# A change to a kernel

A Trainium2 kernel in raw Bass. Each change is traced through the code before it is run; then its result is given, and at the end why.

## The inputs

From the reference program:

~~~python
D_MODEL = 1024
BATCH = 1
SEQ = 1024
DEPTH = 2
SSD_HEADS = 8
SSD_HEAD_DIM = 64
SSD_GROUPS = 2
SSD_STATE = 128
SSD_CONV = 5
SSD_CHUNK = 128
SSD_INNER = SSD_HEADS * SSD_HEAD_DIM
SSD_XBC = SSD_INNER + 2 * SSD_GROUPS * SSD_STATE
GMLP_GROUPS = 4
GMLP_GROUP_DIM = 64
GMLP_WIDTH = GMLP_GROUPS * GMLP_GROUP_DIM
GMLP_CHUNK = 128
ATTN_HEADS = 4
ATTN_HEAD_DIM = 64
ATTN_WIDTH = ATTN_HEADS * ATTN_HEAD_DIM
ATTN_WINDOWS = (128, 512, 2048)
ATTN_DILATIONS = (1, 4, 16)
REL_BUCKETS = 32
REL_MAX_DISTANCE = 1024
MIX_WIDTH = SSD_INNER + GMLP_WIDTH + ATTN_WIDTH
IN_WIDTHS = (SSD_XBC, SSD_INNER, 2 * SSD_HEADS, GMLP_WIDTH, GMLP_WIDTH, ATTN_WIDTH, ATTN_WIDTH, ATTN_WIDTH)
IN_WIDTH = SSD_XBC + SSD_INNER + 2 * SSD_HEADS + 2 * GMLP_WIDTH + 3 * ATTN_WIDTH
FFN_DIM = 2816
FFN_CONV = 3
NORM_EPS = 1e-6
NEG_INF = -1e30
kernel_name = 'hybrid_ssd_gmlp_dilated_attn_encoder'
_drawn_inputs = setup_inputs
def setup_inputs(seed: int = 0) -> dict:
    key = jax.random.key(seed)
    ks = jax.random.split(key, 24)
    nrm = lambda k, shape, scale: jax.random.normal(k, shape, jnp.float32) * scale
    dt0 = jnp.exp(jax.random.uniform(ks[5], (DEPTH, 2, SSD_HEADS), jnp.float32,
                                     math.log(1e-3), math.log(1e-1)))
    return {
        'x': nrm(ks[0], (BATCH, SEQ, D_MODEL), 1.0),
        'mix_norm_gain': 1.0 + nrm(ks[1], (DEPTH, D_MODEL), 0.02),
        'w_in': nrm(ks[2], (DEPTH, D_MODEL, IN_WIDTH), D_MODEL ** -0.5),
        'ssd_conv_w': nrm(ks[3], (DEPTH, SSD_CONV, SSD_XBC), SSD_CONV ** -0.5),
        'ssd_conv_b': nrm(ks[4], (DEPTH, SSD_XBC), 0.02),
        'ssd_dt_bias': dt0 + jnp.log(-jnp.expm1(-dt0)),
        'ssd_a_log': jnp.log(jax.random.uniform(ks[6], (DEPTH, 2, SSD_HEADS), jnp.float32, 1.0, 16.0)),
        'ssd_d': 1.0 + nrm(ks[7], (DEPTH, SSD_HEADS), 0.02),
        'ssd_out_gain': 1.0 + nrm(ks[8], (DEPTH, SSD_INNER), 0.02),
        'gmlp_v_gain': 1.0 + nrm(ks[9], (DEPTH, GMLP_WIDTH), 0.02),
        'gmlp_w_s': nrm(ks[10], (DEPTH, GMLP_GROUPS, GMLP_CHUNK, GMLP_CHUNK), GMLP_CHUNK ** -0.5),
        'gmlp_b_s': 1.0 + nrm(ks[11], (DEPTH, GMLP_GROUPS, GMLP_CHUNK), 0.02),
        'attn_q_gain': 1.0 + nrm(ks[12], (DEPTH, ATTN_HEAD_DIM), 0.02),
        'attn_k_gain': 1.0 + nrm(ks[13], (DEPTH, ATTN_HEAD_DIM), 0.02),
        'rel_bias_table': nrm(ks[14], (REL_BUCKETS, ATTN_HEADS), 0.2),
        'w_out': nrm(ks[15], (DEPTH, MIX_WIDTH, D_MODEL), MIX_WIDTH ** -0.5),
        'ffn_norm_gain': 1.0 + nrm(ks[16], (DEPTH, D_MODEL), 0.02),
        'ffn_w_up': nrm(ks[17], (DEPTH, D_MODEL, 2 * FFN_DIM), D_MODEL ** -0.5),
        'ffn_conv_w': nrm(ks[18], (DEPTH, FFN_CONV, 2 * FFN_DIM), FFN_CONV ** -0.5),
        'ffn_conv_b': nrm(ks[19], (DEPTH, 2 * FFN_DIM), 0.02),
        'ffn_w_down': nrm(ks[20], (DEPTH, FFN_DIM, D_MODEL), FFN_DIM ** -0.5),
    }
def setup_inputs(seed=0):
    import zlib
    import numpy as np
    out = dict(_drawn_inputs(seed))
    spreads = {}
    factors = {'ssd_d': 7.777,
     'ssd_out_gain': 3.649,
     'gmlp_v_gain': 7.428,
     'gmlp_b_s': 7.479,
     'attn_q_gain': 8.0,
     'attn_k_gain': 8.0,
     'rel_bias_table': 4.821,
     'ffn_norm_gain': 3.344,
     'ffn_conv_b': 3.377}
    for name, (base, spread) in spreads.items():
        noise = np.random.default_rng([zlib.crc32(name.encode()), seed]).standard_normal(out[name].shape)
        drawn = base * np.exp(spread * noise) if base else spread * noise
        out[name] = __import__('jax').numpy.asarray(drawn.astype(out[name].dtype))
    for name, factor in factors.items():
        out[name] = (out[name] * factor).astype(out[name].dtype)
    return out
~~~

## The kernel

This version passes the check below. Parts that the changes do not touch are left out, as marked.

~~~python
import concourse.bass as bass
from concourse import mybir
from contextlib import ExitStack
import numpy as np
F32 = mybir.dt.float32
F32R = mybir.dt.float32r
ALU = mybir.AluOpType
ACT = mybir.ActivationFunctionType
AX = mybir.AxisListType
P = 128
DEPTH, SEQ, DM = 2, 1024, 1024
KT = DM // P
NT = SEQ // P
HALF = 512
HEADS, HD, GROUPS, STATE = 8, 64, 2, 128
INNER = HEADS * HD
XBC_T = (INNER + 2 * GROUPS * STATE) // P
CONV = 5
GG, GW = 4, 256
AH_, AD, AW = 4, 64, 256
FFN = 2816
FT = FFN // P
UC = 256
NG = FFN // UC
XBC_U = XBC_T * P // UC
QKV_U, TOK_U = 3, 4
# ... lines 27 to 29 left out
SLOTS = 2
EPS = 1e-6
NBUCK = 32
STEPS = NT * AH_
A_XBC = QKV_U * NT
A_TOK = A_XBC + 2 * XBC_T
A_UP = A_TOK + TOK_U * NT
A_FILLS = A_UP + 8 * NG
A_BANK = ([0, 1, 2, 5, 3, 4, 6, 0] + [(1, 2, 0)[i % 3] for i in range(2 * NT)]
          + [i % 2 for i in range(2 * XBC_T + TOK_U * NT)])
B_FILLS = 4 * OUT_U + 16 * NG
BF = 2 * KT
W_ORDER = [(dt, th) for dt in range(4) for th in range(2)] + [(dt, th) for th in range(2) for dt in range(4, KT)]
T_ORDER = [(dt, th) for th in range(2) for dt in range(KT)]
# ... lines 44 to 47 left out
    for i, (_, th) in enumerate(norm_order(n)):
        if th in seen:
# ... lines 50 to 70 left out
        self.eng, self.sem, self.per = eng, sem, per_pass
# ... lines 72 to 79 left out
def trunk(nc, xT, wst, params, consts, onehot, lnrow, table, outT):
    xspill = nc.dram_tensor("xspill", (P, KT, SEQ), F32, kind="Internal").ap()
    xbc_d = nc.dram_tensor("xbc_d", (NT, P, XBC_T, P), F32, kind="Internal").ap()
# ... lines 83 to 87 left out
    with ExitStack() as ctx:
        top = [-(-nc.sbuf_base // 32) * 32]
        def place(name, shape, at=None, dt=F32):
            size = 4 * int(np.prod(shape[1:]))
            if at is None:
                at = top[0]
                top[0] += -(-size // 32) * 32
            return nc.alloc_sbuf_tensor_at(name, shape, dt, offset=at)
        RAW = place("RAW", [P, 2, 1024])
        WH = place("WH", [P, SLOTS, 2048], dt=F32R)
# ... lines 98 to 115 stand in the diff
        EA = place("EA", [P, 16])
        VSS = place("VSS", [P, NT])
        VR = place("VR", [P, NT])
        YSS = place("YSS", [P, NT, 2])
# ... lines 120 to 125 stand in the diff
        QGN = place("QGN", [P, 1])
        ident, tri_f, tri_b, ones = (CST[:, i * P:(i + 1) * P] for i in range(4))
# ... lines 128 to 134 left out
        x_at = top[0]
        top[0] += KT * SEQ * 4
        X = place("X", [P, KT, SEQ], x_at)
# ... lines 138 to 143 stand in the diff
        SQ = place("SQ", [P, 4, HALF], u_at + 24576)
        HF = place("HF", [P, 4, HALF], u_at + 32768)
        ROW = place("ROW", [AH_, 2 * SEQ], u_at + 40992)
# ... lines 147 to 164 stand in the diff
        JUNK = place("JUNK", [P, GROUPS, 256], u_at + 16384)
# ... lines 166 to 172 stand in the diff
        CVG = place("CVG", [P, 2, SEQ], u_at + 24608)
        CVV = place("CVV", [P, 2, SEQ], u_at + 32800)
# ... lines 175 to 193 left out
        PS = ctx.enter_context(nc.psum_tensor("PS", [P, 8, HALF], F32))
        def sem(name):
            return ctx.enter_context(nc.semaphore(name))
# ... lines 197 to 201 left out
        a_full, a_free, b_full, b_free = sem("a_full"), sem("a_free"), sem("b_full"), sem("b_free")
# ... lines 203 to 207 left out
        wdt_ready, pad_zero = sem("wdt_ready"), sem("pad_zero")
# ... lines 209 to 212 left out
        gv_done, vinv_ready, vr_ready, v_step = sem("gv_done"), sem("vinv_ready"), sem("vr_ready"), sem("v_step")
        dtf_full, dtf_ready = sem("dtf_full"), sem("dtf_ready")
# ... lines 215 to 221 stand in the diff
            sem("ra_t_full"), sem("ra_bst"), sem("ra_xw"), sem("ra_s_full"), sem("ra_done"), sem("ra_step"))
        ast_ready, t_full, bst_ready, xs_ready = sem("ast_ready"), sem("t_full"), sem("bst_ready"), sem("xs_ready")
# ... lines 224 to 229 left out
        qsq_ready, qinv_ready, st_done = sem("qsq_ready"), sem("qinv_ready"), sem("st_done")
        qr_ready, qn_ready, qt_full, qt_ready, q_step = (
# ... lines 232 to 237 stand in the diff
        yn_ready, yt_full, yh_ready, yl_ready = sem("yn_ready"), sem("yt_full"), sem("yh_ready"), sem("yl_ready")
# ... lines 239 to 241 left out
        def settle(eng):
            eng.sem_inc(settled, 1)
        def bank(b, n=1):
            return PS[:, b, :] if n == 1 else PS[:, b:b + n, :].rearrange("p a b -> p (a b)")
        def half(th):
            return slice(th * HALF, (th + 1) * HALF)
        def own(h):
# ... lines 249 to 254 stand in the diff
                def unit(u):
                    for hf in range(2):
                        sp.wait_ge(w_ready, (l * UNITS + u) * 2 + hf + 1)
                        sp.dma_start(RAW[:, hf, :], wst[l * UNITS + u, hf]).then_inc(raw_full[hf], 16)
                if last - first == 1:
# ... lines 260 to 264 left out
            sp.dma_start(CST[:], consts[:, :]).then_inc(cst_in, 16)
            for i in range(4):
                k, th = slice(i % 2 * 4, i % 2 * 4 + 4), i // 2
                sp.dma_start(X[:, k, half(th)], xT[:, k, half(th)]).then_inc(x_in[i], 16)
            def toe(l, j):
                i, h = divmod(j, AH_)
                if j < 2:
                    sp.wait_ge(qt_full, l * 4 + 2)
                else:
                    sp.wait_ge(lg_ready, l * STEPS + j - 1)
# ... lines 275 to 277 left out
            def gates(l, c):
                sp.wait_ge(zg_used, l * NT + c + 1)
                sp.dma_start(ZG[:, c % 2], tok_d[0:4, :, c, :].rearrange("u p n -> p u n")
                             ).then_inc(zg_full[c % 2], 16)
            for l in range(DEPTH):
                if l == 0:
                    weights(l, 0, 4)
                    sp.wait_ge(row_sb, 1)
                    sp.dma_start(row_d[:, :], ROW[:]).then_inc(row_out, 16)
                    sp.wait_ge(row_out, 16)
# ... lines 288 to 291 left out
                    sp.wait_ge(toe_out, 16 * AH_)
# ... lines 293 to 301 left out
                for par in range(2):
                    sp.wait_ge(xbc_out[par], (l + 1) * 16 * (XBC_T // 2))
# ... lines 304 to 312 stand in the diff
                            settle(sp)
                        sp.wait_ge(av_done, (l + 1) * STEPS)
# ... lines 315 to 321 stand in the diff
                sp.wait_ge(yn_ready, (l + 1) * NT)
                sp.wait_ge(yt_full, 2 + (l + 1) * NT)
                sp.dma_start(X[:], xspill[:, :, :]).then_inc(x_back, 16)
                weights(l, 14, UNITS)
            sp.wait_ge(b_free, BF + 4 + DEPTH * B_FILLS)
            sp.dma_start(outT[:, :, :], X[:]).then_inc(y_out, 16)
            sp.wait_ge(y_out, 16)
        @block.gpsimd
        def _(pool):
            pool.sem_inc(w_ready, 2)
            with pool.Fori(0, DEPTH * UNITS // SLOTS) as r:
                for s in range(SLOTS):
                    for hf in range(2):
                        n = (r * SLOTS + s) * 2 + hf
                        pool.wait_ge(raw_full[hf], 16 * (r * SLOTS + s + 1))
                        if hf == 0:
                            pool.wait_ge(w_used, r * SLOTS + s + 1)
# ... lines 339 to 342 left out
                        nc.gpsimd.tensor_tensor(WL[:, s, hf * 1024:(hf + 1) * 1024], RAW[:, hf, :],
                                                hi.bitcast(F32), ALU.subtract).then_inc(w_ready, 1)
        @block.tensor
        def _(pe):
# ... lines 347 to 400 left out
            def tokens_part(s, t, k, b, release=False):
                tok, cols = slice(t * P, (t + 1) * P), slice(k * UC, (k + 1) * UC)
# ... lines 403 to 444 left out
            for l in range(DEPTH):
                a0, b0 = l * A_FILLS, l * B_FILLS
# ... lines 447 to 500 left out
                for f in range(2 * XBC_T):
                    if f in between:
                        between[f]()
                    u, (ct, th) = QKV_U + f // 4, divmod(f % 4, 2)
                    if f % 4 == 0:
                        unit_ready(l, u)
                    bank_ready(a0, A_XBC + f)
                    columns_tile(u, u % SLOTS, ct, th, A_BANK[A_XBC + f], f % 4 == 0).then_inc(a_full, 1)
# ... lines 509 to 520 stand in the diff
                    pe.wait_ge(pr_ready, sb + j + 1)
                    if sb + j:
                        pe.wait_ge(pta_ready, sb + j)
                        pe.wait_ge(ptd_ready, sb + j)
                    for t in range(NT):
                        last = nc.tensor.transpose(PS[:, 4 + t // 4, (t % 4) * P:(t % 4 + 1) * P],
                                                   LG[:, j % 2, t * P:(t + 1) * P], ident)
# ... lines 528 to 542 stand in the diff
                scores(0)
                for j in range(STEPS):
# ... lines 545 to 547 left out
                    tokens_tile(a0, A_TOK + j, u, t)
                    if j + 1 < STEPS:
                        scores(j + 1)
# ... lines 551 to 565 stand in the diff
                    pe.wait_ge(ra_bst, n + 1)
                    pe.wait_ge(ra_xw, n + 1)
                    if not first:
                        pe.wait_ge(ra_done, n)
                    for g in range(GROUPS):
                        last = nc.tensor.matmul(PS[:, 2 + 3 * par, g * 256:(g + 1) * 256],
# ... lines 572 to 589 stand in the diff
                    ra_state(i - 1, 1 - par)
# ... lines 591 to 593 left out
                def chunk_turn(i2, par):
# ... lines 595 to 615 left out
                def chunk(i2, par, end):
# ... lines 617 to 620 left out
                    for d in range(2):
                        for g in range(GROUPS):
                            cols = slice(g * 256, (g + 1) * 256)
# ... lines 624 to 635 left out
                    pe.sem_inc(xbs_used, 1)
# ... lines 637 to 639 left out
                    for g in range(GROUPS):
                        last = nc.tensor.matmul(PS[:, 7, g * 256:(g + 1) * 256], BC[:, 0, g, :],
# ... lines 642 to 648 stand in the diff
                        sums(n + 1, 1)
                    pe.wait_ge(xs_ready, n + 1)
                    pe.wait_ge(chunk_done, 1 + n)
                    for g in range(GROUPS):
                        pe.wait_ge(w_masked, 2 + n * 2 + g + 1)
                        for h in range(4):
                            e = g * 4 + h
# ... lines 656 to 662 stand in the diff
                for c in range(NT):
                    chunk(c // 2, c % 2, c == NT - 1)
                pe.wait_ge(yz_ready, 2 + (l + 1) * NT)
                for c in range(NT):
                    n, par = l * NT + c, c % 2
                    pe.wait_ge(yl_ready, 1 + n)
                    for k in (4, 5, 6, 7, 0, 1, 2, 3):
# ... lines 670 to 676 stand in the diff
                n = 2 * l + 1
                for i, (dt, th) in enumerate(W_ORDER):
                    u, ct = divmod(dt, 2)
                    s = (IN_U + u) % SLOTS
# ... lines 681 to 687 left out
                def up(g, unit, s, part):
                    columns_unit(l, unit, s, a0 + A_UP + g * 8 + part * 4, True)
                def down(g, unit, s, spread=False):
                    unit_ready(l, unit)
                    pe.wait_ge(act_ready, 1 + (l * NG + g) * 2 + 2)
                    n0 = b0 + 4 * OUT_U + g * 16
                    for i, (dt, th) in enumerate(T_ORDER):
                        if spread and i == 10:
                            norm_spread(2 * l + 2, 0)
                        if spread and i == 13:
                            norm_back(2 * l + 2, 0)
                        tok = half(th)
                        pe.wait_ge(b_free, BF + n0 + i + 1)
                        for k in range(2):
                            last = mm3(bank(4 + i % 4), wtile(s, k * 1024 + dt * P),
                                       (AHI[:, k, tok], ALO[:, k, tok]), k == 0, k == 1,
                                       w_used if i == k == 0 else None)
                        last.then_inc(b_full, 1)
# ... lines 706 to 718 stand in the diff
            A = nc.scalar.activation
            def squares(n, b_value, first, end):
                for i in range(first, end):
# ... lines 722 to 732 left out
                    A(to, X[:, dt, half(th)], ACT.Square).then_inc(sq_ready, 1)
            def root(n, th):
                act.wait_ge(inv_ready, 2 * n + th + 1)
                A(IR[:, th], MS[:, th], ACT.Sqrt).then_inc(rs_ready, 1)
            def high_norm(n, th, first, end):
                for k in range(first, end):
                    i = (2 * n + th) * KT + k
                    act.wait_ge(hf_ready, i + 1)
# ... lines 741 to 747 stand in the diff
                high_norm(0, 0, 0, 4)
# ... lines 749 to 787 left out
            for l in range(DEPTH):
                a0, b0 = l * A_FILLS, l * B_FILLS
# ... lines 790 to 827 left out
                def tap(ti):
# ... lines 829 to 833 left out
                    act.wait_ge(a_free, 4 + a0 + A_XBC + 2 * ti + 2)
                    if ti >= 2:
                        act.wait_ge(xbc_out[ti % 2], 16 * (l * (XBC_T // 2) + ti // 2))
# ... lines 837 to 839 left out
                def silu_out(ti):
                    act.wait_ge(conv_done, l * XBC_T + ti + 1)
                    A(CV[:, ti % 2, :], CV[:, ti % 2, :], ACT.Silu).then_inc(silu_done, 1)
                    act.wait_ge(silu_done, l * XBC_T + ti + 1)
                    act.dma_start(xbc_d[:, :, ti, :].rearrange("c p n -> p c n"),
                                  CV[:, ti % 2, :].rearrange("p (c n) -> p c n", c=NT)).then_inc(xbc_out[ti % 2], 16)
                def softplus():
# ... lines 847 to 850 left out
                    A(SPL[:], SPL[:], ACT.Ln, bias=1.0).then_inc(sp_ready, 1)
                def decays():
                    act.wait_ge(acs_ready, l + 1)
                    A(LDT[:], U[:], ACT.Ln)
                    A(EACS[:], ACS[:], ACT.Exp)
                    A(CDEC[:], CDEC[:], ACT.Exp)
                    step.then(A(DEC[:], DEC[:], ACT.Exp))
# ... lines 858 to 863 stand in the diff
                act.wait_ge(dtf_full, l + 1)
                A(DTF[:], PS[0:32, 2:4, :].rearrange("p a b -> p (a b)"), ACT.Copy).then_inc(dtf_ready, 1)
# ... lines 866 to 880 left out
                sb = l * STEPS
                def exps(j):
                    i, h = divmod(j, AH_)
                    act.wait_ge(lg_ready, sb + j + 1)
                    A(LG[:, j % 2, :], LG[:, j % 2, :], ACT.Exp, scale=-1.0, bias=MN[:, h:h + 1],
# ... lines 886 to 894 stand in the diff
                        if q < 2:
                            act.wait_ge(xbc_out[q], 16 * (l + 1) * (XBC_T // 2))
                        else:
                            act.wait_ge(tok_out[q % 2], 16 * (l * 4 + q // 2))
                    act.wait_ge(a_full, a0 + A_TOK + j + 1)
                    A(ST[:, q % 2, t, :], PS[:, A_BANK[A_TOK + j], 0:UC], ACT.Copy).then_inc(a_free, 1)
                def gate(q):
                    act.wait_ge(a_free, 4 + a0 + A_TOK + 4 * q + 4)
                    A(ST[:, q % 2], ST[:, q % 2], ACT.Silu if q < 4 else ACT.Gelu_apprx_tanh).then_inc(st_done, 1)
# ... lines 904 to 906 left out
                    if q >= 6:
                        for t in range(4):
# ... lines 909 to 911 left out
                            A(GSQ[:], ST[:, q % 2, t, :], ACT.Square, accum_out=VSS[:, n:n + 1]).then_inc(gv_done, 1)
# ... lines 913 to 921 stand in the diff
                        gate(j // 4)
                for i in range(NT):
                    n, par = l * NT + i, i % 2
                    act.wait_ge(ra_t_full, n + 1)
                    A(BSTA[:, par, :], PS[:, 1 + 3 * par, 0:GROUPS * STATE], ACT.Copy).then_inc(ra_bst, 1)
                    if i == 3:
                        act.wait_ge(vinv_ready, l + 1)
                        A(VR[:], VSS[:], ACT.Sqrt).then_inc(vr_ready, 1)
# ... lines 930 to 938 left out
                for c in range(NT):
                    n, par = l * NT + c, c % 2
                    act.wait_ge(ab_full, 1 + n * 4)
                    A(AST[:], DTA[:, c, :], ACT.Copy).then_inc(ast_ready, 1)
                    act.wait_ge(t_full, n + 1)
                    act.wait_ge(yz_ready, n + 1)
                    A(XS[:, par], bank(0), ACT.Copy).then_inc(xs_ready, 1)
# ... lines 946 to 971 left out
                with act.Fori(0, NG) as g:
                    n = l * NG + g
                    af = a0 + A_UP + g * 8
                    def take(x):
                        part, ct = divmod(x, 2)
                        act.wait_ge(f_conv, 1 + n * 4 + max(x - 1, 0))
                        for th in range(2):
                            f = 2 * x + th
                            act.wait_ge(a_full, af + f + 1)
                            A(FPAD[:, x % 2, 1 + th * HALF:1 + (th + 1) * HALF], bank(f % 4), ACT.Copy
                              ).then_inc(a_free, 1)
                        act.wait_ge(a_free, 4 + af + 2 * x + 2)
                        if part:
                            act.wait_ge(act_ready, 1 + n * 2)
                        at = PAR["ffn_conv"][0] + (part * FT + ct) * 4
                        A((CVG, CVV)[part][:, ct, :], FPAD[:, x % 2, 1:1 + SEQ], ACT.Identity,
                          scale=PARM[:, bass.ds(g * 8 + at + 1, 1)], bias=PARM[:, bass.ds(g * 8 + at + 3, 1)]
                          ).then_inc(f_tap, 1)
# ... lines 990 to 1006 left out
        def _(dve):
            TT, STT, TS = nc.vector.tensor_tensor, nc.vector.scalar_tensor_tensor, nc.vector.tensor_scalar
# ... lines 1009 to 1098 left out
            dve.sem_inc(xbs_used, 2)
            dve.sem_inc(zg_used, 2)
            for l in range(DEPTH):
                a0, b0 = l * A_FILLS, l * B_FILLS
                if l == 0:
                    first_norm()
                    dve.sem_inc(b_free, BF)
# ... lines 1106 to 1124 stand in the diff
                        h = f % 2 * 2 + x
                        dve.wait_ge(qh_ready, l * 2 * AH_ + 2 * f + x + 1)
                        STT(lo[own(h), h // 2, :], bank(6, 2)[own(h)], gain[own(h)],
                            hi[own(h), h, :].bitcast(F32), ALU.mult, ALU.subtract).then_inc(qt_ready, 1)
                step = Steps(dve, q_step, 4)
                step.begin(l)
                for m in range(2):
                    dve.wait_ge(qsq_ready, l * 2 + m + 1)
                    step.then(nc.vector.reduce_sum(QSS[:, m], JUNK8[:].rearrange("p t (h e) -> p (t h) e", e=AD), AX.X))
# ... lines 1134 to 1145 stand in the diff
                cstep.begin(l)
                def conv5(ti):
                    dve.wait_ge(tap_done, l * XBC_T + ti + 1)
                    for n, j in enumerate((0, 1, 3, 4)):
                        ins = STT(CV[:, ti % 2, :], PAD[:, ti % 2, j:j + SEQ],
# ... lines 1151 to 1160 left out
                TT(U[:], U[:], raw[:, :, 16:32], ALU.add).then_inc(u_ready, 1)
# ... lines 1162 to 1175 left out
                TT(DEC[:], tot, ACS[:], ALU.subtract).then_inc(acs_ready, 1)
# ... lines 1177 to 1180 left out
                TT(NACS[:], LDT[:], ACS[:], ALU.subtract).then_inc(ldt_ready, 1)
                for ti in range(3, XBC_T - 1):
                    conv5(ti)
                sb = l * STEPS
                def logits(j):
                    h = j % AH_
                    dve.wait_ge(s_full, sb + j + 1)
                    dve.wait_ge(toe_full[j % 2], 16 * (l * (STEPS // 2) + j // 2 + 1))
                    if j >= 2:
                        dve.wait_ge(pt_full, sb + j - 1)
                    else:
                        dve.wait_ge(conv_done, (l + 1) * XBC_T - 1 + j)
                    settle(dve)
                    nc.vector.tensor_tensor_reduce(
                        out=LG[:, j % 2, :], in0=bank(2, 2), in1=TOE[:, j % 2, :],
# ... lines 1196 to 1233 stand in the diff
                    dve.wait_ge(gv_done, (l + 1) * NT)
                    step.then(TS(VSS[:], VSS[:], 1.0 / GW, EPS, ALU.mult, ALU.add))
# ... lines 1236 to 1317 left out
                def normalise(c):
# ... lines 1319 to 1321 left out
                    for g in range(GROUPS):
                        cols = slice(g * 256, (g + 1) * 256)
# ... lines 1324 to 1326 left out
                def low_part(c):
                    dve.wait_ge(yh_ready, 1 + l * NT + c + 1)
                    cols = slice(c * P, (c + 1) * P)
                    TT(HL[:, :, cols], bank(2 * (c % 2), 2).rearrange("p (k n) -> p k n", k=KT),
                       HH[:, :, cols].bitcast(F32), ALU.subtract).then_inc(yl_ready, 1)
# ... lines 1332 to 1339 left out
                def add(i, n0, order=T_ORDER):
# ... lines 1341 to 1343 left out
                    TT(x, bank(4 + i % 4), x, ALU.add).then_inc(b_free, 1)
                dve.wait_ge(x_back, 16 * (l + 1))
                ffn_norm(2 * l + 1, lambda i: add(i, b0, W_ORDER))
                dve.wait_ge(h_ready, (2 * l + 2) * 2 * KT)
                for x in range(2):
# ... lines 1349 to 1355 stand in the diff
                    n = l * NG + g
# ... lines 1357 to 1412 left out
def weight_stream(w_in, w_out, w_up, w_down):
    def cols(w, a):
        return w[:, a:a + UC].reshape(2, 4, P, UC).transpose(0, 2, 1, 3).reshape(2, P, 1024)
    def rows(w, a):
# ... lines 1417 to 1420 left out
        after = dt0 + 16
# ... lines 1422 to 1463 left out
        par=parameters(i), consts=chip_constants(), onehot=onehot, lnrow=lnrow, table=i["rel_bias_table"])
# ... lines 1465 to 1472 left out
~~~

## The check

Each version is built for the chip and then run in the instruction-level simulator with its race detector on. The run must end, and the outputs must be finite and agree with the reference within bounds. A version can fail by a data race, a semaphore race, a deadlock, NaN or inf, wrong values, a read of memory that it has not written, or a refusal by the build. The simulator fills memory that was never written with NaN and refuses most reads of bytes that still belong to an earlier tile.

## Change 1, to the kernel above

~~~diff
--- before.py
+++ after.py
@@ -98,18 +98,20 @@
         WL = place("WL", [P, SLOTS, 2048], dt=F32R)
         PARM = place("PARM", [P, NPAR])
         CST = place("CST", [P, 4 * P])
-        GSQ = place("GSQ", [P, UC], top[0])
+        QSL = place("QSL", [P, AH_, P], top[0], F32R)
         WD = place("WD", [P, KT, 32], dt=F32R)
         U = place("U", [P, NT, 16])
+        LDT = place("LDT", [P, NT, 16])
+        VS = place("VS", [P, P], top[0])
+        DT = place("DT", [P, NT, 16])
+        GSQ = place("GSQ", [P, UC], top[0])
+        ACS = place("ACS", [P, NT, 16])
+        DEC = place("DEC", [P, NT, 16])
         MN = place("MN", [P, AH_], top[0])
         RSUM = place("RSUM", [P, 2, AH_], top[0] + 32)
         RC = place("RC", [P, AH_], top[0] + 64)
         SPL = place("SPL", [P, NT, 16])
-        LDT = place("LDT", [P, NT, 16])
-        DT = place("DT", [P, NT, 16])
         DTA = place("DTA", [P, NT, 16])
-        ACS = place("ACS", [P, NT, 16])
-        DEC = place("DEC", [P, NT, 16])
         EACS = place("EACS", [P, NT, 16])
         CDEC = place("CDEC", [P, NT, 16])
         WST = place("WST", [P, NT, 16])
@@ -120,6 +122,7 @@
         YR = place("YR", [P, NT, 2])
         MS = place("MS", [P, 2, 4], top[0])
         IR = place("IR", [P, 2, 4], top[0] + 32)
+        FOLD = place("FOLD", [P, AD], top[0])
         QSS = place("QSS", [P, 2, NT * AH_])
         TAB = place("TAB", [NBUCK, AH_], top[0])
         NACS = place("NACS", [P, NT, 16])
@@ -138,6 +141,7 @@
         KX = place("KX", [P, AH_, SEQ], x_at, F32R)
         QH = place("QH", [P, AH_, SEQ], x_at + 4 * AH_ * SEQ, F32R)
         YT = place("YT", [P, NT, INNER + GW], x_at)
+        YA = place("YA", [P, 2, SEQ], x_at + 4 * NT * (INNER + GW))
         u_at = top[0]
         assert u_at + 57376 <= nc.sbuf_top, (u_at + 57376, nc.sbuf_top)
         ACC = place("ACC", [P, SEQ], u_at + 16384)
@@ -147,18 +151,17 @@
         OH = place("OH", [NBUCK, 2 * SEQ], u_at + 49184)
         KN = place("KN", [P, NT, AW], u_at)
         QN = place("QN", [P, NT, AW], u_at + 8192)
-        V = place("V", [P, NT, AW], u_at + 16384)
-        JUNK8 = place("JUNK8", [P, NT, AW], u_at + 24576)
-        QL = place("QL", [P, 2, SEQ], u_at + 24576, F32R)
+        VX = place("VX", [P, NT, AH_, 2 * AD], u_at + 16384, F32R)
+        JUNK8 = place("JUNK8", [P, NT, AW], u_at + 32768)
         PAD = place("PAD", [P, 2, SEQ + 4], u_at + 32768)
         CV = place("CV", [P, 2, SEQ], u_at + 40992)
         DTF = place("DTF", [32, SEQ], u_at + 40992 + 4096)
         KL = place("KL", [P, 2, SEQ], u_at + 49184, F32R)
+        QL = place("QL", [P, 2, SEQ], u_at + 49184, F32R)
         TOE = place("TOE", [P, 2, SEQ], u_at)
-        PT = place("PT", [P, 2, NT, P], u_at + 8192)
+        PTX = place("PTX", [P, 2, NT, P], u_at + 8192, F32R)
         LG = place("LG", [P, 2, SEQ], u_at + 32768)
         ST = place("ST", [P, 2, 4, UC], u_at + 40992)
-        YA = place("YA", [P, NT, AW], u_at + 49184)
         SEG1 = place("SEG1", [P, 4, 4, P], u_at)
         YN = place("YN", [P, 2, INNER], u_at)
         ZG = place("ZG", [P, 2, 4, UC], u_at + 8192)
@@ -166,7 +169,8 @@
         IDR = place("IDR", [P, P], u_at + 18432, F32R)
         FAR = place("FAR", [P, 2, P], u_at + 18944, F32R)
         AST = place("AST", [P, 16], u_at + 19968)
-        XBS = place("XBS", [P, 2, XBC_T, P], u_at + 24576)
+        XBS = place("XBS", [P, 2, XBC_T, P], u_at + 49184)
+        XBR = place("XBR", [P, 2, XBC_T, P], u_at)
         AHI = place("AHI", [P, 2, SEQ], u_at, F32R)
         ALO = place("ALO", [P, 2, SEQ], u_at + 8192, F32R)
         FPAD = place("FPAD", [P, 2, SEQ + 2], u_at + 16384)
@@ -215,7 +219,7 @@
         dt_full, u_ready, sp_ready, dta_ready = sem("dt_full"), sem("u_ready"), sem("sp_ready"), sem("dta_ready")
         acs_full, acs_ready, dec_ready, wst_ready = sem("acs_full"), sem("acs_ready"), sem("dec_ready"), sem("wst_ready")
         sp_step, dt_step = sem("sp_step"), sem("dt_step")
-        xbs_full = [sem("xbs_full0"), sem("xbs_full1")]
+        xbs_full = [sem(f"xbs_full{i}") for i in range(4)]
         zg_full = [sem("zg_full0"), sem("zg_full1")]
         xbs_used, zg_used = sem("xbs_used"), sem("zg_used")
         ra_t_full, ra_bst, ra_xw, ra_s_full, ra_done, ra_step = (
@@ -232,6 +236,7 @@
             sem("qr_ready"), sem("qn_ready"), sem("qt_full"), sem("qt_ready"), sem("q_step"))
         toe_full = [sem("toe_full0"), sem("toe_full1")]
         qh_ready, kx_in, qx_in = sem("qh_ready"), sem("kx_in"), sem("qx_in")
+        vh_ready, qs_ready, vo_ready, fold_done = sem("vh_ready"), sem("qs_ready"), sem("vo_ready"), sem("fold_done")
         s_full, lg_ready, pr_ready = sem("s_full"), sem("lg_ready"), sem("pr_ready")
         pt_full, pta_ready, ptd_ready, av_done = sem("pt_full"), sem("pta_ready"), sem("ptd_ready"), sem("av_done")
         att_done, att_step = sem("att_done"), sem("att_step")
@@ -249,6 +254,8 @@
             return slice(AD * (h % 2), AD * (h % 2) + AD)
         def per_head(t, w=HD):
             return t.unsqueeze(2).to_broadcast((P, t.shape[1], w))
+        def back(i):
+            return XBS[:, i % 4] if i % 4 < 2 else XBR[:, i % 2]
         @block.sync
         def _(sp):
             def weights(l, first, last):
@@ -304,9 +311,12 @@
                     settle(sp)
                 sp.wait_ge(s_full, (l + 1) * STEPS)
                 for i in range(NT):
-                    sp.wait_ge(xbs_used, l * 2 * NT + i + 1)
-                    sp.dma_start(XBS[:, i % 2], xbc_d[NT - 1 - i]).then_inc(xbs_full[i % 2], 16)
-                    if i == 3:
+                    if i == 2:
+                        sp.wait_ge(lg_ready, (l + 1) * STEPS)
+                    if i >= 4:
+                        sp.wait_ge(xbs_used, l * 2 * NT + i - 3)
+                    sp.dma_start(back(i), xbc_d[NT - 1 - i]).then_inc(xbs_full[i % 4], 16)
+                    if i == 5:
                         weights(l, 13, 14)
                         for par in range(2):
                             sp.wait_ge(tok_out[par], (l + 1) * 16 * 4)
@@ -315,7 +325,7 @@
                         for c in range(2):
                             gates(l, c)
                 for c in range(NT):
-                    sp.wait_ge(xbs_used, l * 2 * NT + NT + c + 1)
+                    sp.wait_ge(xbs_used, l * 2 * NT + (NT - 1 + c if c >= 2 else 5 + c))
                     sp.dma_start(XBS[:, c % 2], xbc_d[c]).then_inc(xbs_full[c % 2], 16)
                     if c >= 2:
                         gates(l, c)
@@ -509,12 +519,13 @@
                 sb = l * STEPS
                 def scores(j):
                     i, h = divmod(j, AH_)
-                    rows, cols = own(h), slice(i * P, (i + 1) * P)
+                    cols = slice(i * P, (i + 1) * P)
                     if j:
                         pe.wait_ge(lg_ready, sb + j)
+                    pe.wait_ge(qs_ready, sb + j + 1)
                     for th in range(2):
                         nc.tensor.matmul(bank(2 + th), QH[:, h, cols], KX[:, h, half(th)], start=True, stop=False)
-                        last = nc.tensor.matmul(bank(2 + th), QL[rows, h // 2, cols], KX[rows, h, half(th)],
+                        last = nc.tensor.matmul(bank(2 + th), QSL[:, h, :], KX[:, h, half(th)],
                                                 start=False, stop=True)
                     last.then_inc(s_full, 1)
                 def turn(j):
@@ -528,15 +539,21 @@
                     last.then_inc(pt_full, 1)
                 def values(j):
                     i, h = divmod(j, AH_)
-                    if h == 0 and i >= 2:
-                        pe.wait_ge(att_done, l * NT + i - 1)
                     pe.wait_ge(pta_ready, sb + j + 1)
                     pe.wait_ge(ptd_ready, sb + j + 1)
+                    if sb + j:
+                        pe.wait_ge(vo_ready, sb + j)
                     for t in range(NT):
-                        last = nc.tensor.matmul(PS[:, 6 + i % 2, h * AD:(h + 1) * AD], PT[:, j % 2, t, :],
-                                                V[:, t, h * AD:(h + 1) * AD],
+                        last = nc.tensor.matmul(PS[:, 6, 0:2 * P], VX[:, t, h, :], PTX[:, :, t, :],
                                                 start=(t == 0), stop=(t == NT - 1))
                     last.then_inc(av_done, 1)
+                def fold_head(j):
+                    i, h = divmod(j, AH_)
+                    if h == 0 and l * NT + i:
+                        pe.wait_ge(att_done, l * NT + i)
+                    pe.wait_ge(vo_ready, sb + j + 1)
+                    nc.tensor.matmul(PS[:, 7, h * AD:(h + 1) * AD], VS[:], FOLD[:], start=True, stop=True
+                                     ).then_inc(fold_done, 1)
                 pe.wait_ge(qt_ready, (l + 1) * 2 * AH_)
                 pe.wait_ge(kx_in, 32 * (l + 1))
                 pe.wait_ge(qx_in, 32 * (l + 1))
@@ -551,15 +568,14 @@
                     turn(j)
                     if j:
                         values(j - 1)
+                    if j >= 2:
+                        fold_head(j - 2)
                 pe.wait_ge(a_full, a0 + A_UP)
                 pe.sem_inc(w_used, 1)
-                values(STEPS - 1)
-                pe.wait_ge(a_free, 4 + a0 + A_UP)
-                pe.wait_ge(lg_ready, sb + STEPS)
                 def ra_turn(i, par):
                     for j in range(6):
                         last = nc.tensor.transpose(PS[:, 3 * par + j // 4, (j % 4) * P:(j % 4 + 1) * P],
-                                                   XBS[:, par, j, :], ident)
+                                                   back(i)[:, j, :], ident)
                     last.then_inc(ra_t_full, 1)
                 def ra_state(i, par, first=False):
                     n = l * NT + i
@@ -572,18 +588,25 @@
                                                 BSTA[:, par, g * P:(g + 1) * P],
                                                 XWA[:, par, g * 256:(g + 1) * 256], start=True, stop=True)
                     last.then_inc(ra_s_full, 1)
-                pe.wait_ge(xbs_full[0], 16 * (l * NT + 1))
+                def tile_in(i):
+                    pe.wait_ge(xbs_full[i % 4], 16 * (l * (6 if i % 4 < 2 else 2) + i // 4 + 1))
+                pe.wait_ge(a_free, 4 + a0 + A_UP)
+                pe.wait_ge(lg_ready, sb + STEPS)
+                tile_in(0)
                 ra_turn(0, 0)
+                values(STEPS - 1)
+                fold_head(STEPS - 2)
                 pe.wait_ge(ra_t_full, l * NT + 1)
                 pe.sem_inc(xbs_used, 1)
-                pe.wait_ge(xbs_full[1], 16 * (l * NT + 1))
+                tile_in(1)
                 ra_turn(1, 1)
+                fold_head(STEPS - 1)
                 ra_state(0, 0, first=True)
                 pe.wait_ge(ra_t_full, l * NT + 2)
                 pe.sem_inc(xbs_used, 1)
                 for i in range(2, NT):
                     par = i % 2
-                    pe.wait_ge(xbs_full[par], 16 * (l * NT + i // 2 + 1))
+                    tile_in(i)
                     ra_turn(i, par)
                     pe.wait_ge(ra_t_full, l * NT + i + 1)
                     pe.sem_inc(xbs_used, 1)
@@ -642,7 +665,7 @@
                                                 XW[:, g * 256:(g + 1) * 256], start=True, stop=True)
                     last.then_inc(sf_full, 1)
                     if not end:
-                        pe.wait_ge(xbs_full[1 - par], 16 * (l * NT + NT // 2 + i2 + par + 1))
+                        pe.wait_ge(xbs_full[1 - par], 16 * (l * 6 + 2 + i2 + par + 1))
                         pe.wait_ge(bst_ready, n + 1)
                         chunk_turn(i2, 1 - par)
                         sums(n + 1, 0)
@@ -656,7 +679,7 @@
                             last = nc.tensor.matmul(PS[:, 4, e * HD:(e + 1) * HD], SEG[par][:, 2 * g, h, :],
                                                     XS[:, par, e * HD:(e + 1) * HD], start=True, stop=True)
                     last.then_inc(yd_full, 1)
-                pe.wait_ge(xbs_full[0], 16 * (l * NT + NT // 2 + 1))
+                pe.wait_ge(xbs_full[0], 16 * (l * 6 + 2 + 1))
                 chunk_turn(0, 0)
                 sums(l * NT, 0)
                 sums(l * NT, 1)
@@ -670,7 +693,7 @@
                         if k == 0:
                             pe.wait_ge(yn_ready, n + 1)
                         cols = slice(k * P, (k + 1) * P)
-                        tile = YN[:, par, cols] if k < 4 else YT[:, c, cols] if k < 6 else YA[:, c, (k - 6) * P:(k - 5) * P]
+                        tile = YN[:, par, cols] if k < 4 else YT[:, c, cols] if k < 6 else YA[:, k - 6, c * P:(c + 1) * P]
                         last = nc.tensor.transpose(PS[:, 2 * par + k // 4, (k % 4) * P:(k % 4 + 1) * P], tile, ident)
                     last.then_inc(yt_full, 1)
                 pe.wait_ge(yl_ready, 2 + (l + 1) * NT)
@@ -706,13 +729,11 @@
                 f0 = IN_U + OUT_U
                 first_unit(l, f0, f0 % SLOTS, a0 + A_UP, 2 * l + 1)
                 up(0, f0 + 1, (f0 + 1) % SLOTS, 1)
-                settle(pe)
-                with pe.Fori(0, NG // 2) as gi:
-                    for odd in range(2):
-                        g, first = gi * 2 + (1 + odd), f0 + 2 + odd * 3
-                        up(g, gi * 6 + first, first % SLOTS, 0)
-                        down(g - 1, gi * 6 + (first + 1), (first + 1) % SLOTS)
-                        up(g, gi * 6 + (first + 2), first % SLOTS, 1)
+                for g in range(1, NG):
+                    u = f0 + 3 * g - 1
+                    up(g, u, u % SLOTS, 0)
+                    down(g - 1, u + 1, (u + 1) % SLOTS)
+                    up(g, u + 2, u % SLOTS, 1)
                 down(NG - 1, UNITS - 1, (UNITS - 1) % SLOTS, l + 1 < DEPTH)
         @block.scalar
         def _(act):
@@ -741,7 +762,12 @@
                     A(HH[:, k, half(th)], HF[:, i % 4, :], ACT.Copy).then_inc(hh_ready, 1)
             def token_out(l, f):
                 act.wait_ge(a_full, l * A_FILLS + f + 1)
-                A((KN, QN, V)[f // NT][:, f % NT, :], PS[:, A_BANK[f], 0:AW], ACT.Copy).then_inc(a_free, 1)
+                m, t = divmod(f, NT)
+                if m < 2:
+                    A((KN, QN)[m][:, t, :], PS[:, A_BANK[f], 0:AW], ACT.Copy).then_inc(a_free, 1)
+                else:
+                    A(VX[:, t, :, 0:AD], PS[:, A_BANK[f], 0:AW].rearrange("p (h e) -> p h e", h=AH_), ACT.Copy
+                      ).then_inc(vh_ready, 1)
             def first_norm():
                 squares(0, 0, 0, 8)
                 root(0, 0)
@@ -858,6 +884,7 @@
                     act.sem_inc(dec_ready, 1)
                 step = Steps(act, sp_step, 3)
                 step.begin(l)
+                act.wait_ge(a_free, 4 + a0 + A_XBC)
                 keys_low()
                 heads_high(2)
                 act.wait_ge(row_out, 16)
@@ -886,9 +913,9 @@
                       accum_out=RSUM[:, i % 2, h:h + 1]).then_inc(pr_ready, 1)
                 def evac(j):
                     act.wait_ge(pt_full, sb + j + 1)
-                    if j >= 2:
-                        act.wait_ge(av_done, sb + j - 1)
-                    A(PT[:, j % 2, 0:4, :].rearrange("p a b -> p (a b)"), bank(4), ACT.Copy).then_inc(pta_ready, 1)
+                    if j:
+                        act.wait_ge(av_done, sb + j)
+                    A(PTX[:, 0].rearrange("p a b -> p (a b)"), bank(4, 2), ACT.Copy).then_inc(pta_ready, 1)
                 def dense_out(j):
                     q, t = divmod(j, 4)
                     if t == 0:
@@ -913,9 +940,9 @@
                 exps(0)
                 for j in range(STEPS):
                     dense_out(j)
-                    evac(j)
                     if j + 1 < STEPS:
                         exps(j + 1)
+                    evac(j)
                     if j == 0:
                         silu_out(7)
                     if j % 4 == 3:
@@ -1106,19 +1133,18 @@
                 dve.wait_ge(h_ready, (2 * l + 1) * 2 * KT)
                 w_dt = par_("w_dt").rearrange("p (k e) -> p k e", k=KT)
                 nc.vector.tensor_copy(WD[:, :, 0:16], w_dt).then_inc(pad_zero, 1)
-                dve.wait_ge(pad_zero, 5 * l + 1)
+                dve.wait_ge(pad_zero, 6 * l + 1)
                 TT(WD[:, :, 16:32], w_dt, WD[:, :, 0:16].bitcast(F32), ALU.subtract).then_inc(wdt_ready, 1)
                 TS(QGN[:], par_("q_gain"), -(AD ** -0.5), None, ALU.mult)
-                for x in range(2):
-                    nc.vector.memset(PAD[:, x, 0:2], 0.0)
-                    last = nc.vector.memset(PAD[:, x, SEQ + 2:SEQ + 4], 0.0)
-                last.then_inc(pad_zero, 1)
-                dve.wait_ge(pad_zero, 5 * l + 2)
                 if l == 0:
                     dve.wait_ge(row_ps, 1)
                     dve.wait_ge(oh_in, 48)
                     STT(ROW[:], PS[0:AH_, 4:8, :].rearrange("p a b -> p (a b)"), -1.0, ROW[:], ALU.mult, ALU.add
                         ).then_inc(row_sb, 1)
+                def value_low(t):
+                    dve.wait_ge(vh_ready, l * NT + t + 1)
+                    TT(VX[:, t, :, AD:2 * AD], PS[:, A_BANK[2 * NT + t], 0:AW].rearrange("p (h e) -> p h e", h=AH_),
+                       VX[:, t, :, 0:AD].bitcast(F32), ALU.subtract).then_inc(a_free, 1)
                 def heads_low(f):
                     lo, hi, gain = ((KL, KX, par_("k_gain")), (QL, QH, QGN))[f // 2]
                     for x in range(2):
@@ -1134,12 +1160,24 @@
                     step.then(TS(QSS[:, m], QSS[:, m], 1.0 / AD, EPS, ALU.mult, ALU.add))
                     nc.vector.reciprocal(QSS[:, m], QSS[:, m]).then_inc(qinv_ready, 1)
                     if m:
+                        value_low(0)
                         heads_low(0)
+                        for t in range(1, 4):
+                            value_low(t)
                     dve.wait_ge(qr_ready, l * 2 + m + 1)
                     q = (KN, QN)[m][:].rearrange("p t (h e) -> p (t h) e", e=AD)
                     TT(q, q, QSS[:, m].unsqueeze(2).to_broadcast((P, NT * AH_, AD)), ALU.mult).then_inc(qn_ready, 1)
                 step.end()
+                value_low(4)
                 heads_low(1)
+                for t in range(5, NT):
+                    value_low(t)
+                for x in range(2):
+                    nc.vector.memset(PAD[:, x, 0:2], 0.0)
+                    last = nc.vector.memset(PAD[:, x, SEQ + 2:SEQ + 4], 0.0)
+                last.then_inc(pad_zero, 1)
+                dve.wait_ge(pad_zero, 6 * l + 2)
+                dve.wait_ge(kx_in, 32 * (l + 1))
                 heads_low(2)
                 heads_low(3)
                 cstep = Steps(dve, conv_step, 3 * XBC_T)
@@ -1196,38 +1234,56 @@
                         scale=1.0, scalar=3e38, op0=ALU.add, op1=ALU.min,
                         accum_out=MN[:, h:h + 1]).then_inc(lg_ready, 1)
                 def evac(j):
-                    dve.wait_ge(pt_full, sb + j + 1)
-                    if j >= 2:
-                        dve.wait_ge(av_done, sb + j - 1)
-                    nc.vector.tensor_copy(PT[:, j % 2, 4:8, :].rearrange("p a b -> p (a b)"), bank(5)
-                                          ).then_inc(ptd_ready, 1)
+                    dve.wait_ge(pta_ready, sb + j + 1)
+                    TT(PTX[:, 1].rearrange("p a b -> p (a b)"), bank(4, 2),
+                       PTX[:, 0].rearrange("p a b -> p (a b)").bitcast(F32), ALU.subtract).then_inc(ptd_ready, 1)
+                def low_query(j):
+                    i, h = divmod(j, AH_)
+                    nc.vector.tensor_copy(QSL[own(h), h, :], QL[own(h), h // 2, i * P:(i + 1) * P]
+                                          ).then_inc(qs_ready, 1)
+                def summed(j):
+                    dve.wait_ge(av_done, sb + j + 1)
+                    if sb + j:
+                        dve.wait_ge(fold_done, sb + j)
+                    nc.vector.reduce_sum(VS[:], PS[:, 6, 0:2 * P].rearrange("p (a q) -> p q a", a=2), AX.X
+                                         ).then_inc(vo_ready, 1)
                 def take(i):
                     n = l * NT + i
                     step.begin(n)
-                    dve.wait_ge(av_done, (n + 1) * AH_)
+                    dve.wait_ge(fold_done, (n + 1) * AH_)
                     if n:
                         dve.wait_ge(att_done, n)
                     step.then(nc.vector.reciprocal(RC[:], RSUM[:, i % 2]))
                     step.end()
-                    TT(YA[:, i, :].rearrange("p (h e) -> p h e", h=AH_),
-                       PS[:, 6 + i % 2, 0:AW].rearrange("p (h e) -> p h e", h=AH_), per_head(RC[:]), ALU.mult
+                    TT(YA[:, :, i * P:(i + 1) * P].rearrange("p f (x e) -> p f x e", x=2),
+                       PS[:, 7, 0:AW].rearrange("p (f x e) -> p f x e", f=2, x=2),
+                       RC[:].rearrange("p (f x) -> p f x", f=2).unsqueeze(3).to_broadcast((P, 2, 2, AD)), ALU.mult
                        ).then_inc(att_done, 1)
+                TT(FOLD[:], ident[:, 0:AD], ident[:, AD:2 * AD], ALU.add)
+                nc.vector.memset(QSL[:].bitcast(F32), 0.0).then_inc(pad_zero, 1)
+                dve.wait_ge(pad_zero, 6 * l + 3)
+                for j in range(AH_):
+                    low_query(j)
                 logits(0)
                 conv5(7)
                 cstep.end()
-                dve.wait_ge(kx_in, 32 * (l + 1))
                 step = Steps(dve, att_step, 1)
                 for j in range(STEPS):
                     if j + 1 < STEPS:
                         logits(j + 1)
+                    if j + AH_ < STEPS:
+                        low_query(j + AH_)
+                    if j:
+                        summed(j - 1)
+                    if j >= 5 and (j - 2) % AH_ == 3:
+                        take((j - 2) // AH_)
                     evac(j)
-                    if j and j % AH_ == 0:
-                        take(j // AH_ - 1)
+                summed(STEPS - 1)
                 dve.wait_ge(a_free, 4 + a0 + A_UP)
                 nc.vector.memset(BW[:, NT, :], 0.0).then_inc(pad_zero, 1)
                 nc.vector.memset(CURF[:], 0.0).then_inc(pad_zero, 1)
                 take(NT - 1)
-                dve.wait_ge(pad_zero, 5 * l + 4)
+                dve.wait_ge(pad_zero, 6 * l + 5)
                 def gate_sums():
                     step = Steps(dve, v_step, 1)
                     step.begin(l)
@@ -1349,7 +1405,7 @@
                     nc.vector.memset(FPAD[:, x, 0:1], 0.0)
                     last = nc.vector.memset(FPAD[:, x, SEQ + 1:SEQ + 2], 0.0)
                 last.then_inc(pad_zero, 1)
-                dve.wait_ge(pad_zero, 5 * l + 5)
+                dve.wait_ge(pad_zero, 6 * l + 6)
                 step = Steps(dve, f_step, 6)
                 def conv(g, x):
                     part, ct = divmod(x, 2)
~~~

### Trace

1. The hunks in order.
- Placement: QSL lies over WD, U and LDT; VS over DT; GSQ over ACS and DEC; FOLD over QSS; YA moves to x_at+24576.
- u_at area: VX at 16384 replaces V; JUNK8 moves to 32768; QL shares 49184 with KL; PTX replaces PT at 8192; XBS moves to 49184; XBR is new at 0.
- Semaphores: `xbs_full` grows to four; vh_ready, qs_ready, vo_ready and fold_done are added. `back(i)` is a new helper.
- Sync queue: the xbc tiles get a ring of four, with new `xbs_used` thresholds.
- TensorE: scores read QSL; values go to bank 6 as [128, 256]; fold_head goes to bank 7; `tile_in` is new; the last values move after `ra_turn(0, 0)`; chunk waits are renumbered; YA is indexed differently; the FFN loop is unrolled.
- ScalarE: V is copied to VX; a wait on a_free is added; evac takes banks 4 and 5; exps comes before evac.
- VectorE: value_low, low_query, summed and the new take; pad_zero goes from 5 to 6 per layer; the PAD memset moves.

2. Small overlays. QSL is 4*128*4 = 2048 bytes, which is WD 1024 + U 512 + LDT 512. VS is 512 bytes on DT. GSQ is 1024 bytes on ACS and DEC. FOLD is 256 bytes on QSS. Do later readers of DT, ACS or DEC exist? The lines of the decay computation are partly left out, so this stays open.

3. pad_zero. Per layer: WD copy 1, PAD 2, QSL 3, BW 4, CURF 5, FPAD 6. The waits 6l+1, 6l+2, 6l+3, 6l+5 and 6l+6 match.

4. KL and QL at one address. `heads_low(2)` writes QL only after `dve.wait_ge(kx_in, 32 * (l + 1))`, when KL has been carried off. JUNK8 (32768..40960) lies under PAD (32768..40992); the PAD memsets now follow the reduce_sum over JUNK8, which VectorE waits for in `step.then`, so those bytes are finished with.

5. V release. Fills 16..23 increment a_free from VectorE instead of ScalarE. Can the order mix? value_low(0) waits vh_ready, which ScalarE raises after its Q copies; the later XBC increments sit behind `act.wait_ge(a_free, 4 + a0 + A_XBC)`. The count stays in order. ScalarE's interleaving of V copies is left out.

6. Scores. QSL[own(h), h] holds the low query and the other 64 partitions are zero, so multiplying by the full KX leaves the own-rows product. low_query(j+4) follows logits(j+1), which waits s_full sb+j+2, so scores(j) has finished reading the slot. qs_ready reaches 4 + 28 = 32 per layer. That holds.

7. Values and fold. First trips: at j=1 TensorE runs values(0); VectorE runs summed(0) after av_done 1; at j=2 fold_head(0) waits vo_ready 1. summed(1) waits fold_done 1, so VS is free. Middle: at j=5, (5-2)%4 = 3 gives take(0), which needs fold_done 4, from fold_head(3) in TensorE's trip 5, which needs summed(3) from trip 4. Trip 6's fold_head(4) waits att_done 1. Last: values(31), fold_head(30), summed(31), fold_head(31), take(7). No cycle shows. PTX[:, 0] is rewritten after av_done sb+j, PTX[:, 1] after pta_ready.

8. YA at x_at+24576 is QH heads 2 and 3. take(i) writes columns of block i only, after fold_done 4(i+1), when scores of block i are done. That closes. The later read `YA[:, k - 6, c * P:(c + 1) * P]` has the same layout.

9. The xbc ring. Slots: i=0,4 in XBS[0]; i=1,5 in XBS[1]; i=2,6 in XBR[0]; i=3,7 in XBR[1]. The gate for a refill is
`if i >= 4: sp.wait_ge(xbs_used, l * 2 * NT + i - 3)`.
For i=4 the value is 1. What raises xbs_used to 1? TensorE's `pe.sem_inc(xbs_used, 1)` follows `pe.wait_ge(ra_t_full, l * NT + 1)`, so its first increment means tile 0 has been transposed. But VectorE still has, before the layer loop and untouched by the diff, `dve.sem_inc(xbs_used, 2)`. The semaphore starts at 2.

10. The old thresholds against that offset: i + 1 at i=2 is 3 = 2 + 1, one TensorE increment, tile 0 used. So the old code counted the two credits. The new one for a ring of four needs i-3 TensorE increments, hence a value of i-1. It waits for i-3, two short. At l=0, i=4 waits for 1 and i=5 for 2, both already met.

11. Follow it. Sync issues i=0 and 1 after s_full 32, waits lg_ready 32, issues i=2 and 3, then at once i=4: `sp.dma_start(back(4), xbc_d[3])` into XBS[0]. TensorE's `ra_turn(0, 0)` reads XBS[0] after `tile_in(0)`, xbs_full[0] >= 16. Nothing orders that read before DMA 4's write, nor DMA 0's write before DMA 4's: Sync waits for neither xbs_full nor a TensorE increment past the credits. The Trainium skill's DMA page says two DMAs through one engine are not ordered and only the completion semaphore orders them. i=5 into XBS[1] likewise passes before ra_turn(1).

12. Does another wait in the queue cover it? The lg_ready wait at i=2 concerns logits, not ra_turn. The weights, tok_out and av_done waits come after i=5's DMA. None covers i=4.

13. Semaphore side: DMAs 0 and 4 both raise xbs_full[0] while in flight, so the wait for 16 can be filled by a mix, as the same page warns. The same two-short error hits the chunk loads: c=0 waits 5, needing 7; c=2 waits 9, which is 7 TensorE increments where 9 are needed.

14. The remaining places. XBR over TOE waits lg_ready 32. XBS over QL waits s_full 32, after the last low_query. Moving values(31) behind ra_turn(0) lets ScalarE write BSTA while VX is read; BSTA's place is left out. The unrolled FFN: u = f0+3g-1 gives f0+2, f0+3, f0+4 for g=1, as before.

15. Forecast. The refill of XBS[0] is unordered with the read of tile 0 and with the earlier DMA on every schedule, since the wait is met by VectorE's credits before any tile is used. A data race on XBS should be reported first; a mixed xbs_full count, and then wrong values, rank behind it.

Verdict before the run: it fails with a data race (chance of passing: 4 in 100).

### Result

The version failed with a data race.

~~~text
RaceCondition: Single-core race (core 0)
WRITE(XBS_115) without proper synchronization with prior op WRITE(XBS_115) that updates xbs_full0 to 16, but this WRITE only waited on xbs_full0 >= 0. Both are SDMA packets (numbered per (queue, engine) ring, over the whole run, in the order their producers registered them): prior is packets on HWDGE queue of SP (qSPDynamicHW) engines 0,1,2,3,4,5,6,7,8,9,10,11,12,13,14,15 (#68 on engine 0); current is packets on HWDGE queue of SP (qSPDynamicHW) engines 0,1,2,3,4,5,6,7,8,9,10,11,12,13,14,15 (#72 on engine 0): same ring (engine 0), but no packet from #68 up to (not including) #72 carries DMB or  [cut]
Prior Instruction I-323 :  SP DMACopy wait:S[s_full]>=32 out=[dt.float32@XBS_115_set:[[2048, 128], [1, 1024]]] in=[dt.float32@xbc_d_set+917504:[[1024, 128], [1, 1024]]] queue=qSPDynamicHW mode=Copy oob_is_err=True cce_op=AluOpType.bypass single_packet=False ant_dge_precooked=True  update:S[xbs_full0]+=16
Current Instruction I-329 :  SP DMACopy wait:S[xbs_used]>=1 out=[dt.float32@XBS_115_set:[[2048, 128], [1, 1024]]] in=[dt.float32@xbc_d_set+393216:[[1024, 128], [1, 1024]]] queue=qSPDynamicHW mode=Copy oob_is_err=True cce_op=AluOpType.bypass single_packet=False ant_dge_precooked=True  update:S[xbs_full0]+=16
~~~

## Trying a fix

Steps 9 to 13 found this fault. I-323 is tile 0's DMA, updating `xbs_full0`; I-329 is tile 4's, waiting for `xbs_used` >= 1, met by VectorE's two credits. The message is cut. Refills need i - 1; chunk loads need 7 + c, then NT + 1 + c.

~~~diff
--- before.py
+++ after.py
@@ -315,5 +315,5 @@
                         sp.wait_ge(lg_ready, (l + 1) * STEPS)
                     if i >= 4:
-                        sp.wait_ge(xbs_used, l * 2 * NT + i - 3)
+                        sp.wait_ge(xbs_used, l * 2 * NT + i - 1)
                     sp.dma_start(back(i), xbc_d[NT - 1 - i]).then_inc(xbs_full[i % 4], 16)
                     if i == 5:
@@ -326,5 +326,5 @@
                             gates(l, c)
                 for c in range(NT):
-                    sp.wait_ge(xbs_used, l * 2 * NT + (NT - 1 + c if c >= 2 else 5 + c))
+                    sp.wait_ge(xbs_used, l * 2 * NT + (NT + 1 + c if c >= 2 else 7 + c))
                     sp.dma_start(XBS[:, c % 2], xbc_d[c]).then_inc(xbs_full[c % 2], 16)
                     if c >= 2:
~~~

Each refill now follows TensorE's read of the tile in its slot, and thereby the completion count of that slot's earlier DMA. Tiles 0 to 3 need no refill credit, and tiles 4 and 5 need only TensorE's first two increments, which wait for no tile after tile 1, so no cycle shows. The remaining risk is a hidden overlay: `values(STEPS - 1)` now runs after `ra_turn(0, 0)`, while `BSTA` and other left-out buffers may share bytes with `VX`, `PTX` or `XBR`. Chance of passing: 77 in 100.

The patched version passed the check.

The pass confirms that the renumbered waits remove the reported race, and no second fault showed; the patched version was not run on a chip. The patch cures the fault and keeps the ring of four; it gives up only loads sent before TensorE's `xbs_used` increment for the tile in their slot. The two edits ran together, so neither is proven alone. The forecast's overlay risk for `BSTA` guessed at left-out lines. The printed lines show no other wait to mend.

## Why change 1 failed

The deciding rule, from the Trainium skill's DMA page, is that one queue does not order a write after an earlier write; only the completion semaphore, waited for in full, does. Before the change `i + 1` counted the starting credits: at i=2 it asked for 3, so TensorE had first waited for tile 0's load and transposed it. A chip could be harmed too (not run): tile 4, which is `xbc_d[3]`, may replace tile 0 before `ra_turn(0, 0)` reads it.

The trace in hindsight. Steps 9 to 11 decided it: the starting credits against the new threshold, followed to the second DMA into XBS[0]. The run reported the write-write pair that step 11 named beside the read.

Recounted at l=0: the failing version waits for 1 and 2 at i=4 and 5, where 3 and 4 are needed; its chunk loads wait for 5 against 7 at c=0, and for 9 against 11 at c=2. The mixed `xbs_full` count of step 13 goes with the same waits, because each refill then follows TensorE's wait for the slot's earlier load.

Step 2 stayed open on left-out lines, and steps 5 and 14 left ScalarE's interleaving and the place of BSTA unseen. The pass of the patched version shows that the simulator objects to none of these; it settles nothing about a chip.

To carry over. When a buffer ring changes depth, recount each wait from the semaphore's starting credits, including increments in another engine's unchanged code, and name which release each threshold really requires.
